# A change to a kernel

A Trainium2 kernel in raw Bass. Each change is traced through the code before it is run; then its result is given, and at the end why.

## The inputs

From the reference program:

~~~python
D_MODEL = 1024
BATCH = 1
SEQ = 1024
DEPTH = 1
MIX_WIDTH = D_MODEL
ATT_WIDTH = MIX_WIDTH // 2
RWKV_WIDTH = MIX_WIDTH - ATT_WIDTH
HD_ATT = 64
H_ATT = ATT_WIDTH // HD_ATT
HD_RWKV = 64
H_RWKV = RWKV_WIDTH // HD_RWKV
Q_LORA = 256
KV_LATENT = 128
IDX_HEADS = 8
IDX_DIM = 64
TOPK_MAX = 256
Q_BLOCK = 128
NUM_BUCKETS = 32
MAX_DISTANCE = 128
DECAY_LORA = 64
AAA_LORA = 64
GATE_LORA = 160
GN_EPS = 64e-5
ATT_COLS = Q_LORA + KV_LATENT + IDX_DIM + IDX_HEADS
RWKV_COLS = 3 * RWKV_WIDTH + DECAY_LORA + AAA_LORA + GATE_LORA
IN_COLS = ATT_COLS + RWKV_COLS
D_FF = -(-8 * D_MODEL // 768) * 256
NORM_EPS = 1e-6
CHUNK = 64
CONV_DIM = D_MODEL // 2
CONV_WIDTH = 3
N_HEADS = 8
NOPE_DIM = 64
ROPE_DIM = 32
V_DIM = 64
Q_LORA_2 = 384
KV_LORA = 256
ROPE_THETA = 10000.0
D_FF_2 = 2816
PLE_DIM = 256
EPS = 1e-6
QK_DIM = NOPE_DIM + ROPE_DIM
SPLIT_SIZES = (CONV_DIM, CONV_DIM, CONV_DIM, Q_LORA_2, KV_LORA, ROPE_DIM, D_MODEL, D_MODEL)
_drawn_inputs = setup_inputs
def setup_inputs(seed=0):
    out = dict(first_inputs(seed))
    for name, value in second_inputs(seed + 1).items():
        if name != "x":
            out[name + "_2"] = value
    return out
def setup_inputs(seed=0):
    import zlib
    import numpy as np
    out = dict(_drawn_inputs(seed))
    spreads = {}
    factors = {'ffn_post_norm': 2.845,
     'q_norm': 4.461,
     'kv_norm': 3.725,
     'idx_k_norm': 5.228,
     'w_decay_up': 8.0,
     'a0': 2.678,
     'k_k': 8.0,
     'ln_x_gain': 3.24,
     'ln_x_bias': 7.032,
     'g_q_lat_2': 8.0,
     'g_kv_lat_2': 8.0,
     'b_ffn_conv_2': 7.71}
    for name, (base, spread) in spreads.items():
        noise = np.random.default_rng([zlib.crc32(name.encode()), seed]).standard_normal(out[name].shape)
        drawn = base * np.exp(spread * noise) if base else spread * noise
        out[name] = __import__('jax').numpy.asarray(drawn.astype(out[name].dtype))
    for name, factor in factors.items():
        out[name] = (out[name] * factor).astype(out[name].dtype)
    return out
~~~

## The kernel

This version passes the check below. Parts that the changes do not touch are left out, as marked.

~~~python
import concourse.bass as bass
from concourse import mybir
import numpy as np
F = mybir.dt.float32
BF = mybir.dt.bfloat16
I32 = mybir.dt.int32
ALU = mybir.AluOpType
ACT = mybir.ActivationFunctionType
AX = mybir.AxisListType.X
MUL, ADD, SUB, MAX = ALU.mult, ALU.add, ALU.subtract, ALU.max
T, D, NT = 1024, 1024, 8
FF = 2816
NM = FF // 128
E05 = float(np.exp(np.float64(-0.5)))
NEG = -1.0e30
FILL = -3.0e38
TAKEN = -3.4e38
SLOT = 2048
NSLOT = 5
# ... lines 20 to 43 left out
    offs, at = {}, 0
# ... lines 45 to 56 left out
class Engine:
    def __init__(self, eng, sem):
        self.eng, self.sem, self.n, self.seen, self.last = eng, sem, 0, {}, None
    def wait(self, *tokens):
        for t in tokens:
            if t is None:
                continue
            if isinstance(t, list):
                self.wait(*t)
                continue
            sem, value = t
            if self.seen.get(sem.name, 0) < value:
                self.eng.wait_ge(sem, value)
                self.seen[sem.name] = value
    def __call__(self, fn, *a, w=(), chain=True, **k):
        self.wait(*w)
        if chain and self.n:
            self.wait((self.sem, self.n))
# ... lines 75 to 77 left out
    def now(self):
        return (self.sem, self.n) if self.n else None
class Tensor(Engine):
    def mm(self, out, lhsT, rhs, start, stop, w=()):
        self.wait(*w)
        self.last = self.eng.matmul(out, lhsT, rhs, start=start, stop=stop, skip_group_check=True)
    def tr(self, out, in_, ident, w=()):
        self.wait(*w)
        self.last = self.eng.transpose(out, in_, ident)
    def done(self):
        if self.last is not None:
            self.last.then_inc(self.sem, 1)
            self.n += 1
            self.last = None
        return (self.sem, self.n)
class Dma:
    def __init__(self, sem):
        self.sem, self.n = sem, 0
    def __call__(self, q, out, in_, w=()):
        q.wait(*w)
# ... lines 98 to 100 left out
def build(nc, I, out, stop=99):
# ... lines 102 to 107 left out
    PE = Tensor(nc.tensor, sem("pe"))
    V = Engine(nc.vector, sem("dve"))
    S = Engine(nc.scalar, sem("act"))
    G = Engine(nc.gpsimd, sem("pool"))
    SP = Engine(nc.sync, sem("sp"))
    dmas = []
    def dma_group(name):
        d = Dma(sem(name))
        dmas.append(d)
        return d
    tt, ts, stt, tc = nc.vector.tensor_tensor, nc.vector.tensor_scalar, nc.vector.scalar_tensor_tensor, nc.vector.tensor_copy
    ttr, tred, act = nc.vector.tensor_tensor_reduce, nc.vector.tensor_reduce, nc.scalar.activation
    gtt, gts = nc.gpsimd.tensor_tensor, nc.gpsimd.tensor_scalar
    TOTAL = 53200
    arena = nc.alloc_sbuf_tensor("arena", [128, TOTAL], F)
    psum = nc.alloc_psum_tensor("psum", [128, 4096], F)
    class Region:
        def __init__(self, a, b):
            self.at, self.end = a, b
        def take(self, *shape):
            n = int(np.prod(shape))
            assert self.at + n <= self.end, (self.at, n, self.end)
            v = arena[:, self.at:self.at + n]
            self.at += n
            if len(shape) == 2:
                v = v.rearrange("p (a b) -> p a b", a=shape[0])
            if len(shape) == 3:
                v = v.rearrange("p (a b c) -> p a b c", a=shape[0], b=shape[1])
            return v
    ring = Region(0, NSLOT * SLOT)
    gl = Region(NSLOT * SLOT, NSLOT * SLOT + 2900)
    W0, W1 = NSLOT * SLOT + 2900, TOTAL
    bank_free = [None] * 8
    bank_age = [0] * 8
    clock = [0]
    ALL = tuple(range(8))
    def take(k=1, among=ALL):
        best = None
        for a in range(0, 8, k):
            ids = list(range(a, a + k))
            if all(b in among and bank_free[b] != "held" for b in ids):
                age = max(bank_age[b] for b in ids)
                if best is None or age < best[0]:
                    best = (age, ids)
        ids = best[1]
        for b in ids:
            PE.wait(bank_free[b])
            bank_free[b] = "held"
        return psum[:, ids[0] * 512:(ids[0] + k) * 512], ids
    def free(ids, tok):
        clock[0] += 1
        for b in ids:
            bank_free[b] = tok
            bank_age[b] = clock[0]
    def together(*gens):
        live = list(gens)
        while live:
            for g in list(live):
                try:
                    next(g)
                except StopIteration:
                    live.remove(g)
            yield
    def run(*gens):
        for _ in together(*gens):
            pass
    def window(gens, depth):
        waiting, live = list(gens), []
        while waiting or live:
            if waiting and len(live) < depth:
                live.append(waiting.pop(0))
            for g in list(live):
                try:
                    next(g)
                except StopIteration:
                    live.remove(g)
            yield
# ... lines 185 to 201 stand in the diff
    def wfree(wt):
        slot_free[wt.i] = PE.done()
    flip = [0]
    def evac(dst, src, w, scale=None):
        flip[0] ^= 1
        if flip[0]:
            if scale is None:
                return V(tc, dst, src, w=w)
            return V(ts, dst, src, scale, None, MUL, w=w)
        return S(act, dst, src, ACT.Copy, scale=1.0 if scale is None else scale, w=w)
    def barrier():
        toks = [PE.done() if PE.last is not None else PE.now(), V.now(), S.now(), G.now()]
        toks += [(d.sem, d.n) for d in dmas if d.n and d not in slot_dma]
        for e in (PE, V, S, G):
            e.wait(*toks)
        return toks
    def finish():
        for d in dmas:
            if d.n:
                SP.wait((d.sem, d.n))
    ident = gl.take(128)
    cols = gl.take(112)
# ... lines 224 to 226 left out
    AB = gl.take(6, 8)
    st = gl.take(64)
    GB = gl.take(1024)
    GB2 = gl.take(1024)
# ... lines 231 to 241 left out
    pd = nc.dram_tensor("p_rows", [1025, 1536], F).ap()
    vbd = nc.dram_tensor("bias_rows", [8, 128, 1152], F)
    def bcast(row, n):
        return row.partition_broadcast(128) if len(row.shape) == 1 else row.to_broadcast([128, n])
    def flat(ap):
        while len(ap.shape) > 1:
            ap = ap.rearrange("a ... -> a ...") if False else ap.squeeze(0) if ap.shape[0] == 1 else ap
# ... lines 249 to 255 stand in the diff
    d_rows = dma_group("rows")
    C = {}
    at = [0]
# ... lines 259 to 261 left out
        C[name] = at[0]
# ... lines 263 to 284 left out
    p, ids = take(1)
# ... lines 286 to 288 left out
    tk = PE.done()
# ... lines 290 to 292 left out
    def col(name, k=0):
        return cols[:, C[name] + k:C[name] + k + 1]
    cs = ph.take(8)
    csb = ph.take(8, 128)
    th = ph.take(8)
    c8 = cols[:, C["c"]:C["c"] + 8]
    a1 = S(act, th, c8, ACT.Tanh, scale=0.5, w=[t_cols])
    V(ts, th, th, 0.5, 0.5, MUL, ADD, w=[a1])
    V(tt, cs, th, c8, MUL)
# ... lines 302 to 346 stand in the diff
        return G(gtt, dst, ss, nhalf[:, 0:shp], ALU.pow, w=[t])
    def to_hT(xt, hT, t, a, b, w):
        for half in range(2):
            p, ids = take(1)
            for k in range(4):
                kk = half * 4 + k
                PE.tr(p[:, k * 128:(k + 1) * 128], xt[:, kk * 128:(kk + 1) * 128], ident, w=w)
            tk = PE.done()
            toks = []
            for k in range(4):
                kk = half * 4 + k
                dst, src = hT[:, kk, t * 128:(t + 1) * 128], p[:, k * 128:(k + 1) * 128]
                if a is None:
# ... lines 360 to 406 stand in the diff
                PE.mm(p[:, 0:n], rhsT[:, k, t * 128:(t + 1) * 128], wt.ap[:, k, 0:n], k == 0, k == kt - 1,
                      w=[wt.tok, *w])
            tk = PE.done()
            if after is not None:
                e = after(t, p, tk)
            else:
# ... lines 413 to 460 stand in the diff
    SP.wait(*barrier())
    lo = Region(W0, W0 + 8192)
    ph = Region(P3, W1)
    muB = lo.take(1536)
    rowB = lo.take(7, 512)
# ... lines 466 to 471 left out
    d_rb(SP, rowB[:, 6, :], bcast(I["r_k"][0:1].rearrange("o h n -> o (h n)"), 512))
    d_rb(SP, muB, bcast(I["mu_shift"][0:1, 0:1536], 1536))
    for i in (2, 3, 4):
        assert slot_free[i] != "held"
        SP.wait(slot_free[i])
# ... lines 477 to 483 stand in the diff
    d_rb(SP, wlo[0:64, :], I["w_decay_up"][0])
    d_rb(SP, wlo[64:128, :], I["w_aaa_up"][0])
    d_rb(SP, wg0, I["w_gate_up"][0, 0:128, :])
    d_rb(SP, wg1[0:32, :], I["w_gate_up"][0, 128:160, :])
    mk = ph.take(1538 - 128)
    base = nc_cols["cum"][0]
# ... lines 490 to 495 left out
    sig, aa, Pi, kk, Pe, Pm, tmp = [ph.take(512) for _ in range(7)]
# ... lines 497 to 509 left out
    tmy = lo.take(512)
    PC = ph.take(8)
    sm = ph.take(6, 8)
# ... lines 513 to 522 stand in the diff
    t_all = [(d_p.sem, d_p.n), (d_st[0].sem, d_st[0].n), (d_st[1].sem, d_st[1].n)]
    raw_used, tmp_used = [None], [None]
    loads, vb_read = {}, [None, None]
# ... lines 526 to 531 left out
    def state_free(t, par, trs, tv_, s):
# ... lines 533 to 553 left out
        p, ids = take(1)
# ... lines 555 to 557 left out
        tk = PE.done()
# ... lines 559 to 562 left out
        for b in (2, 4, 8, 16, 32):
# ... lines 564 to 571 left out
            if extra:
                A, B, dst = extra.pop(0)
                V.wait(rb_read[0])
# ... lines 575 to 589 left out
        p, ids = take(1)
        for q in range(4):
            PE.mm(p[:, q * 64:(q + 1) * 64], XT[:, q, :], LV[:, q, :], q == 0, True, w=[tX, tLV])
        p2, ids2 = take(1)
# ... lines 594 to 596 left out
        tk = PE.done()
# ... lines 598 to 600 left out
        e2 = S(act, flat4(UT[s][lo_:hi_]), p2[lo_:hi_, :], ACT.Copy, w=[tk])
# ... lines 602 to 609 left out
        p2, i2 = take(1)
# ... lines 611 to 614 left out
        tk = PE.done()
# ... lines 616 to 634 left out
        p2, i2 = take(1)
        for q in range(4):
            PE.mm(p2[:, q * 2:q * 2 + 2], sig[:, q * 128:(q + 1) * 128], mask("tot"), True, True)
        tk = PE.done()
# ... lines 639 to 647 left out
        r_, k_ = mx[:, 0:512], mx[:, 512:1024]
        V(tt, kk, k_, rowB[:, 2, :], MUL)
        V(tt, tmp, kk, kk, MUL, w=[tmp_used[0]])
# ... lines 651 to 669 left out
        for src, dst, w in ((Pe, aT, va), (Pm, rT[s], vr), (kn[s], kT, vk), (bt[s], bT, g3)):
# ... lines 671 to 686 left out
    def with_state(t):
        s = t % 2
        py, iy = take(1)
# ... lines 690 to 716 left out
        for h in range(8):
            q, par = h // 2, h % 2
            PE.mm(py[:, h * 64:(h + 1) * 64], RB[s][:, par * 4 + q, :], SA[:, h * 64:(h + 1) * 64], False, False)
            PE.mm(py[:, h * 64:(h + 1) * 64], RK[s][:, par * 4 + q, :], Vt[:, h * 64:(h + 1) * 64], False, h == 7)
        tk = PE.done()
# ... lines 722 to 724 left out
        free(iy, V(tc, Y, py, w=[tk, yst[0]]))
# ... lines 726 to 737 left out
        V(tt, Y, Y, tmy, ADD, w=[gb_])
# ... lines 739 to 742 left out
        p, ids = take(1)
        for q in range(4):
            PE.tr(p[:, q * 128:(q + 1) * 128], Y[:, q * 128:(q + 1) * 128], ident, w=[v])
        tk = PE.done()
        yst[0] = tk
# ... lines 748 to 758 stand in the diff
    if stop == 3:
# ... lines 760 to 869 stand in the diff
    d_a = dma_group("attw")
    z = V(nc.vector.memset, relb[32:33, :], NEG)
    d_a(SP, wuk, I["w_uk"][0].rearrange("h c d -> c h d"))
    d_a(SP, wuv, I["w_uv"][0].rearrange("h c d -> c h d"))
    d_a(SP, relb[0:32, :], I["rel_bias"])
# ... lines 875 to 877 left out
        p, ids = take(1)
        PE.mm(p[0:8, 0:n], relb[0:33, :], oh[0:33, o:o + n], True, True, w=[t_a, z])
        tk = PE.done()
# ... lines 881 to 885 left out
    p, ids = take(1)
    for q in range(4):
        PE.tr(p[:, q * 128:(q + 1) * 128], wuk[:, 2 * q:2 * q + 2, :].rearrange("p a b -> p (a b)"), ident)
    tk = PE.done()
    e = V(tc, wukT.rearrange("p a b -> p (a b)"), p, w=[tk])
    free(ids, e)
    wt = wload(I["w_uq"][0].rearrange("r h d -> r (h d)"), 2, 512)
# ... lines 893 to 896 left out
    s1 = ph.take(4, 8)
    Lfree, pfree, ofree, qfree = [None] * 2, [None] * 2, [None] * 2, [None] * 2
    n_ = 0
    yfree = None
    def head_start(h):
        q, par = h // 2, h % 2
        t_M[h] = d_M[par](SP, Mh[par], bass.AP(vbd, h * 128 * 1152 + 127, [[1151, 128], [1, 1024]]), w=[tv, qfree[par]])
        if par == 0:
            p, ids = take(2)
# ... lines 906 to 912 stand in the diff
        p, ids = take(2)
        for half in range(2):
            PE.mm(p[:, half * 512:(half + 1) * 512], wukT[64 * par:64 * par + 64, q, :],
                  qT1[64 * par:64 * par + 64, half * 512:(half + 1) * 512], True, True, w=[eqs[0], e])
        tk = PE.done()
# ... lines 918 to 921 left out
    def head_tile(h, t, i):
        q, par = h // 2, h % 2
        if t == 0:
            head_start(h)
        W = (t + 1) * 128
        p, ids = take(2)
# ... lines 928 to 930 left out
        tk = PE.done()
        L = Lg[i][:, 0:W]
        win_ = Mh[par][:, 896 - 128 * t:896 - 128 * t + W]
        if t < 2:
            v = V(ttr, out=L, in0=p[:, 0:W], in1=win_, scale=1.0, scalar=-3e38, op0=ADD, op1=MAX,
                  accum_out=s1[:, 0, i:i + 1], w=[tk, t_M[h], Lfree[i]])
            free(ids, v)
        else:
            v = V(tt, L, p[:, 0:W], win_, ADD, w=[tk, t_M[h], Lfree[i]])
            free(ids, v)
            V(ttr, out=L, in0=L, in1=maskb[:, moff[t]:moff[t] + W], scale=1.0, scalar=-3e38, op0=ADD, op1=MAX,
              accum_out=s1[:, 0, i:i + 1])
# ... lines 943 to 948 left out
        toks = []
# ... lines 950 to 961 left out
        p, ids = take(1)
        for b in range(t + 1):
            PE.mm(p[:, 0:128], ckv[:, b, :], pT[i][:, b, :], b == 0, b == t, w=toks)
        tk = PE.done()
# ... lines 966 to 970 left out
        p, ids = take(1)
# ... lines 972 to 979 left out
    for t in range(NT):
        p, ids = take(1)
        for q in range(4):
            PE.tr(p[:, q * 128:(q + 1) * 128], ya[:, t, q * 128:(q + 1) * 128], ident, w=[yfree])
        tk = PE.done()
        e = V(tc, mixT[:, 0:4, t * 128:(t + 1) * 128], p.rearrange("p (q n) -> p q n", q=4), w=[tk])
        free(ids, e)
    if stop == 5:
        finish()
        return dict(mixT=mixT)
# ... lines 990 to 1028 stand in the diff
    hT1 = arena[:, W0:W0 + 8192].rearrange("p (a b) -> p a b", a=8)
    x1tok = post(y, GB, x_in, x1d, hT1, 2, 3, yreg, None)
    if stop == 6:
        finish()
        return dict(hT=hT1)
    def down(w_dram, fT, yv, w=()):
        toks = []
        for half in range(2):
            PE.wait(*[b for b in bank_free])
# ... lines 1038 to 1048 left out
    barrier()
    ph = Region(W0 + 8192, W1)
# ... lines 1051 to 1079 left out
    PE.wait(V.now())
    barrier()
    y = hT1
    down(I["w_ffn_down"][0], fT, y)
    barrier()
    hT2 = arena[:, W0 + 8192:W0 + 16384].rearrange("p (a b) -> p a b", a=8)
# ... lines 1086 to 1088 left out
        return dict(hT=hT2)
    SP.wait(*barrier())
    w2 = I["w_in_2"][0]
    H0 = W0 + 16384
    lo = Region(W0, W0 + 8192)
    ph = Region(H0, W1)
    obT = lo.take(4, 1024)
    qlT = lo.take(3, 1024)
    kpe = lo.take(8, 32)
    kvlT = ph.take(2, 1024)
    trig = ph.take(2, 128)
    P8 = ph.at
    lat = ph.take(8, 672)
# ... lines 1102 to 1105 left out
    invf = ph.take(16)
    ang, nn, rr = ph.take(128), ph.take(128), ph.take(128)
    d_pos = dma_group("pos")
    d_pos(SP, pos_i[0:8, :].bitcast(I32), I["positions_2"][0].rearrange("(t p) -> t p", p=128))
# ... lines 1110 to 1116 stand in the diff
    free(ids, V(tc, pos, p[:, 0:8], w=[PE.done()]))
    a3 = ang.rearrange("p (t j) -> p t j", t=8)
    V(tt, a3, pos.unsqueeze(2).to_broadcast([128, 8, 16]), invf.unsqueeze(1).to_broadcast([128, 8, 16]), MUL)
    BIG = 12582912.0
# ... lines 1121 to 1125 left out
    for i, ph0 in enumerate((0.25, 0.0)):
# ... lines 1127 to 1136 left out
        V.wait(t_trig)
    cos3 = trig[:, 0, :].rearrange("p (t j) -> p t j", t=8)
    sin3 = trig[:, 1, :].rearrange("p (t j) -> p t j", t=8)
    def lat_norm(a, n):
        x_ = lat[:, :, a:a + n]
# ... lines 1142 to 1147 left out
    for t in range(NT):
        ts_ = slice(t * 128, (t + 1) * 128)
        p, ids = take(2)
# ... lines 1151 to 1153 left out
        tk = PE.done()
        for j in range(5):
            dst = qlT[:, j, ts_] if j < 3 else kvlT[:, j - 3, ts_]
            cc = col("q_lat", j) if j < 3 else col("kv_lat", j - 3)
            if j < 4:
                e1 = V(ts, dst, p[:, j * 128:(j + 1) * 128], cc, None, MUL, w=[tk], chain=False)
            else:
                e2 = S(act, dst, p[:, j * 128:(j + 1) * 128], ACT.Copy, scale=cc, w=[tk], chain=False)
# ... lines 1162 to 1172 left out
        return dict(kpe=kpe, qlT=qlT, kvlT=kvlT)
    SP.wait(*barrier())
    ph = Region(P8, W1)
    qkb = ph.take(8, 384)
# ... lines 1177 to 1183 left out
    s1 = ph.take(4, 8)
    ob = ph.take(2, 256)
    t_cr = d_pos(SP, crn, I["c_corner"])
    SC = float(96 ** -0.5)
    Lfree, pfree = [None] * 3, [None] * 3
    for hh in range(2):
        for which in range(2):
# ... lines 1191 to 1197 stand in the diff
                q1, q2 = q4[:, :, :, 64:80], q4[:, :, :, 80:96]
                R = [ro[:, i, :].rearrange("p (t h j) -> p t h j", t=8, h=4) for i in range(4)]
                V(tt, R[0], q1, c4, MUL, w=[S.now(), PE.now()])
                V(tt, R[1], q2, s4, MUL)
# ... lines 1202 to 1205 left out
            else:
# ... lines 1207 to 1209 left out
                def split(t, p, tk):
                    pp = p.rearrange("p (h n) -> p h n", h=4)
                    a = V(tc, k4[:, t, :, 0:64], pp[:, :, 0:64], w=[tk])
                    b = S(act, Vv[:, t, :].rearrange("p (h n) -> p h n", h=4), pp[:, :, 64:128], ACT.Copy, w=[a])
# ... lines 1214 to 1220 stand in the diff
            S.wait(PE.now())
            for t in range(NT):
                p, ids = take(1)
                for h in range(4):
# ... lines 1225 to 1228 left out
            V.wait(PE.now())
            S.wait(PE.now())
            t_qk = [V.now(), S.now()]
        py_of = {}
        def head_tile2(t, h, i):
            W = (t + 1) * 128
# ... lines 1235 to 1239 left out
            L = Lg[i][:, 0:W]
            sm_ = s1[:, :, (t % 2) * 4 + h:(t % 2) * 4 + h + 1]
            v = V(ttr, out=L, in0=p[:, 0:W], in1=crn[:, 1024 - W:1024], scale=1.0, scalar=-3e38, op0=ADD, op1=MAX,
                  accum_out=sm_[:, 0, :], w=[tk, t_cr, Lfree[i]])
# ... lines 1244 to 1247 left out
            toks = []
# ... lines 1249 to 1284 left out
        PE.wait(V.now(), S.now())
    if stop == 9:
        finish()
        return dict(obT=obT)
    barrier()
    ph = Region(H0, W1)
# ... lines 1291 to 1295 left out
    def cm(wt, m, xT, kt, w=()):
        p, ids = take(2)
# ... lines 1298 to 1302 left out
    for c in range(2):
# ... lines 1304 to 1306 left out
        for m in range(2):
            q = c * 2 + m
            B = tb[m]
# ... lines 1310 to 1327 left out
    for c in range(4):
# ... lines 1329 to 1333 left out
        for m in range(2):
            q = c * 2 + m
            B = tb[m]
# ... lines 1337 to 1349 left out
        for x_ in (wga, wao, wgb, wbo):
            wfree(x_)
    t_mx = V.now()
    barrier()
# ... lines 1354 to 1358 left out
    barrier()
    V.wait(t_g)
# ... lines 1361 to 1364 left out
        return dict(hT=hT3)
    barrier()
# ... lines 1367 to 1380 left out
    for c in range(11):
        wga = wload(wf2[:, c * 256:(c + 1) * 256], 8, 256)
        wup = wload(wf2[:, 2816 + c * 256:2816 + (c + 1) * 256], 8, 256)
        for m in range(2):
            f = c * 2 + m
            B = tb[m]
# ... lines 1387 to 1398 left out
    barrier()
    y = hT3
    down(I["w_ffn_down_2"][0], fS, y)
    barrier()
    V.wait(t_g)
# ... lines 1404 to 1407 left out
        return dict(hT=hT4)
    SP.wait(*barrier())
    ph = Region(W0 + 8192, W1)
# ... lines 1411 to 1418 left out
        p, ids = take(1)
        PE.tr(p[:, 0:128], pin[:, t, 0:128], ident, w=[t_pp])
        PE.tr(p[:, 128:256], pin[:, t, 128:256], ident)
        tk = PE.done()
# ... lines 1423 to 1447 left out
    barrier()
# ... lines 1449 to 1462 left out
    table, hot, corner, _ = constants()
    arrays, I = {}, {}
    given = {n: np.ascontiguousarray(inputs[n]) for n in _SHAPES}
    given.update(c_table=table, c_hot=hot, c_corner=corner)
    for name, a in given.items():
        arrays[f"in_{name}"] = a
        I[name] = nc.dram_tensor(f"in_{name}", a.shape, mybir.dt.from_np(a.dtype), kind="ExternalInput").ap()
# ... lines 1470 to 1473 left out
~~~

## The check

Each version is built for the chip and then run in the instruction-level simulator with its race detector on. The run must end, and the outputs must be finite and agree with the reference within bounds. A version can fail by a data race, a semaphore race, a deadlock, NaN or inf, wrong values, a read of memory that it has not written, or a refusal by the build. The simulator fills memory that was never written with NaN and refuses most reads of bytes that still belong to an earlier tile.

## Change 1, to the kernel above

~~~diff
--- before.py
+++ after.py
@@ -185,17 +185,17 @@
     slot_mem = [ring.take(SLOT) for _ in range(NSLOT)]
     slot_dma = [dma_group(f"w{i}") for i in range(NSLOT)]
     slot_free = [None] * NSLOT
-    slot_at = [0]
+    slot_age = [0] * NSLOT
     slots_used = [NSLOT]
     class Weight:
         pass
     def wload(src, kt, cols):
-        i = slot_at[0]
-        slot_at[0] = (i + 1) % slots_used[0]
+        i = min((j for j in range(slots_used[0]) if slot_free[j] != "held"), key=lambda j: slot_age[j])
+        clock[0] += 1
+        slot_age[i] = clock[0]
         wt = Weight()
         wt.i = i
         wt.ap = slot_mem[i][:, 0:kt * cols].rearrange("p (k c) -> p k c", k=kt)
-        assert slot_free[i] != "held"
         wt.tok = slot_dma[i](SP, wt.ap, src.rearrange("(k p) c -> p k c", p=128), w=[slot_free[i]])
         slot_free[i] = "held"
         return wt
@@ -249,7 +249,8 @@
             if len(ap.shape) > 1 and ap.shape[0] != 1:
                 break
         return ap
-    ph = Region(W0, W1)
+    SCR = W1 - 3700
+    ph = Region(SCR, W1)
     rows = ph.take(128)
     rowsF = ph.take(2, 128)
     z0 = V(nc.vector.memset, rows, 0.0)
@@ -302,45 +303,48 @@
     t_cs = V(tc, csb, cs.unsqueeze(2).to_broadcast([128, 8, 128]))
     adaw = I["ada_w"][0]
     modc = ph.take(48)
-    prow = ph.take(2, 1024)
     nrow = ph.take(2, 1024)
     d_gb = dma_group("gb")
     tg = None
     for g, (j, nm) in enumerate(((2, "mix_post_norm"), (5, "ffn_post_norm"))):
-        d_gb(S, prow[:, g, :], bcast(I["ada_b"][0:1, j * 1024:(j + 1) * 1024], 1024))
+        d_gb(S, (GB, GB2)[g], bcast(I["ada_b"][0:1, j * 1024:(j + 1) * 1024], 1024))
         tg = d_gb(S, nrow[:, g, :], bcast(I[nm][0:1, :], 1024))
     pc, idc = take(1)
-    mark = 0
-    for j in (0, 1, 2, 3, 4, 5):
-        for q in range(4):
-            wt = wload(adaw[:, j * 1024 + q * 256:j * 1024 + (q + 1) * 256], 8, 256)
-            if j in (2, 5):
-                p, ids = take(1)
-                for k in range(8):
-                    PE.mm(p[:, 0:256], csb[:, k, :], wt.ap[:, k, :], k == 0, k == 7, w=[wt.tok, t_cs])
-                wfree(wt)
-                dst = (GB if j == 2 else GB2)[:, q * 256:(q + 1) * 256]
-                gi = 0 if j == 2 else 1
-                t1 = V(tt, dst, p[:, 0:256], prow[:, gi, q * 256:(q + 1) * 256], ADD, w=[PE.now(), tg])
-                V(tt, dst, dst, nrow[:, gi, q * 256:(q + 1) * 256], MUL)
-                free(ids, t1)
-            else:
-                for m in range(2):
-                    cc = j * 8 + q * 2 + m
+    pc2, idc2 = take(1)
+    ab = cols[:, C["ada_b"]:C["ada_b"] + 48]
+    def modulation(js):
+        for j in js:
+            for q in range(4):
+                wt = wload(adaw[:, j * 1024 + q * 256:j * 1024 + (q + 1) * 256], 8, 256)
+                if j in (2, 5):
+                    p, ids = take(1)
                     for k in range(8):
-                        PE.mm(pc[:, cc:cc + 1], wt.ap[:, k, m * 128:(m + 1) * 128], cs[:, k:k + 1],
-                              k == 0, k == 7, w=[wt.tok, t_cs])
-                wfree(wt)
-    tk = PE.done() if PE.last is not None else PE.now()
-    ab = cols[:, C["ada_b"]:C["ada_b"] + 48]
-    V(tt, modc[:, 0:16], pc[:, 0:16], ab[:, 0:16], ADD, w=[tk])
-    t1 = V(tt, modc[:, 24:40], pc[:, 24:40], ab[:, 24:40], ADD)
-    free(idc, t1)
-    for o, s, g, nm in ((0, 8, 0, "mix_pre"), (24, 32, 2, "ffn_pre")):
+                        PE.mm(p[:, 0:256], csb[:, k, :], wt.ap[:, k, :], k == 0, k == 7, w=[wt.tok, t_cs])
+                    wfree(wt)
+                    dst = (GB if j == 2 else GB2)[:, q * 256:(q + 1) * 256]
+                    gi = 0 if j == 2 else 1
+                    t1 = V(tt, dst, p[:, 0:256], dst, ADD, w=[PE.now(), tg])
+                    V(tt, dst, dst, nrow[:, gi, q * 256:(q + 1) * 256], MUL)
+                    free(ids, t1)
+                else:
+                    for m in range(2):
+                        cc = j * 8 + q * 2 + m
+                        for k in range(8):
+                            PE.mm((pc if j < 2 else pc2)[:, cc:cc + 1], wt.ap[:, k, m * 128:(m + 1) * 128], cs[:, k:k + 1],
+                                  k == 0, k == 7, w=[wt.tok, t_cs])
+                    wfree(wt)
+                    mod_tok[0] = PE.now()
+                yield
+        tk = mod_tok[0]
+        o, s, g, nm = (0, 8, 0, "mix_pre") if js[0] == 0 else (24, 32, 2, "ffn_pre")
+        t1 = V(tt, modc[:, o:o + 16], (pc if js[0] == 0 else pc2)[:, o:o + 16], ab[:, o:o + 16], ADD, w=[tk])
+        free(idc if js[0] == 0 else idc2, t1)
         V(stt, AB[:, g, :], modc[:, s:s + 8], 1.0, cols[:, C[nm]:C[nm] + 8], ADD, MUL)
-        t_ab = V(tc, AB[:, g + 1, :], modc[:, o:o + 8])
+        t_ab[0] = V(tc, AB[:, g + 1, :], modc[:, o:o + 8])
+        yield
+    t_ab, mod_tok = [None], [None]
     V(tc, AB[:, 4, :], cols[:, C["mix2"]:C["mix2"] + 8])
-    t_ab = V(tc, AB[:, 5, :], cols[:, C["ffn2"]:C["ffn2"] + 8])
+    V(tc, AB[:, 5, :], cols[:, C["ffn2"]:C["ffn2"] + 8])
     def rstd(dst, ss, n, eps, w=()):
         t = V(ts, ss, ss, 1.0 / n, eps, MUL, ADD, w=w)
         shp = ss.shape[1]
@@ -360,47 +364,64 @@
                     toks.append(V(tc, dst, src, w=[tk], chain=False) if half else S(act, dst, src, ACT.Copy, w=[tk], chain=False))
                 elif half == 0:
                     toks.append(V(ts, dst, src, AB[:, a, kk:kk + 1], AB[:, b, kk:kk + 1] if b is not None else 0.0,
-                                  MUL, ADD, w=[tk, t_ab], chain=False))
+                                  MUL, ADD, w=[tk, t_ab[0]], chain=False))
                 else:
                     toks.append(S(act, dst, src, ACT.Identity, scale=AB[:, a, kk:kk + 1],
-                                  bias=AB[:, b, kk:kk + 1] if b is not None else 0.0, w=[tk, t_ab], chain=False))
+                                  bias=AB[:, b, kk:kk + 1] if b is not None else 0.0, w=[tk, t_ab[0]], chain=False))
             free(ids, toks)
         return toks
     def fixed_free(dma, e, dst, src, w):
         return dma(e, dst, src, w=w)
-    def norm_in(xt, sq, k, w):
-        a = S(act, sq, xt, ACT.Square, accum_out=st[:, k:k + 1], w=w)
-        r = rstd(st[:, 16 + k:17 + k], st[:, k:k + 1], 1024, 1e-6, w=[a])
-        return V(ts, xt, xt, st[:, 16 + k:17 + k], None, MUL, w=[r])
     x_in = I["x"][0]
-    HT_A = W0
     hT = arena[:, W0:W0 + 8192].rearrange("p (a b) -> p a b", a=8)
-    barrier()
-    ph = Region(W0 + 8192, W1)
+    M0 = W0 + 8192
+    ph = Region(M0, SCR)
     xt = [ph.take(1024) for _ in range(3)]
     sq = ph.take(1024)
     d_x = [dma_group(f"x{i}") for i in range(3)]
     used = [None] * 3
-    for t in range(NT):
+    def x_tile(t):
         i = t % 3
-        tx = d_x[i](SP, xt[i], x_in[t * 128:(t + 1) * 128, :], w=[used[i]])
-        tn = norm_in(xt[i], sq, i, [tx])
-        to_hT(xt[i], hT, t, 0, 1, [tn])
+        tx = d_x[i](S, xt[i], x_in[t * 128:(t + 1) * 128, :], w=[used[i]])
+        yield
+        a = S(act, sq, xt[i], ACT.Square, accum_out=st[:, i:i + 1], w=[tx])
+        r = rstd(st[:, 16 + i:17 + i], st[:, i:i + 1], 1024, 1e-6, w=[a])
+        yield
+        v = V(ts, xt[i], xt[i], st[:, 16 + i:17 + i], None, MUL, w=[r])
+        to_hT(xt[i], hT, t, 0, 1, [v])
         used[i] = PE.now()
+        yield
+    run(modulation((0, 1)))
+    run(window([x_tile(t) for t in range(NT)], 3))
     if stop == 1:
         finish()
         return hT
     barrier()
-    ph = Region(W0 + 8192, W1)
-    mixT = ph.take(8, 1024)
-    att = ph.take(8, 456)
+    mixT = Region(M0, M0 + 8192).take(8, 1024)
+    spill = arena[:, M0:M0 + 4096]
+    ph = Region(M0, M0 + 8192)
+    cqT = ph.take(2, 1024)
+    ckv = ph.take(8, 128)
+    ckvT = ph.take(1024)
+    iqT = ph.take(4, 1024)
+    ph = Region(M0 + 8192, SCR)
+    scores = ph.take(4224)
     lora = ph.take(3, 1024)
     P3 = ph.at
     stage = [ph.take(8, 256) for _ in range(2)]
-    lprev = ph.take(1024)
+    rl = [ph.take(1024) for _ in range(2)]
+    lprev = rl[0]
+    ikT = ph.take(1024)
+    att = ph.take(8, 456)
+    iw = ph.take(8, 8)
+    kvB = ph.take(128)
+    ikB = ph.take(64)
+    zrow = ph.take(12)
+    ikk = rl[1].rearrange("p (t n) -> p t n", t=8)
+    sqa = stage[0]
     win = I["w_in"][0]
-    def tokens_out(wt, n, rhsT, dst_of, kt=8, w=(), scale=None, after=None):
-        toks = []
+    def tokens_out(wt, n, rhsT, dst_of, kt=8, w=(), scale=None, after=None, toks=None):
+        toks = [] if toks is None else toks
         for t in range(NT):
             p, ids = take(1)
             for k in range(kt):
@@ -413,48 +434,150 @@
                 e = evac(dst_of(t), p[:, 0:n], [tk], scale)
             free(ids, e)
             toks.append(e)
+            yield
         wfree(wt)
-        return toks
-    zrow = ph.take(1536)
+    def h8(ap):
+        return ap.rearrange("p (h n) -> p h n", h=8)
+    def b8(ap, n=64):
+        return ap.unsqueeze(2).to_broadcast([128, 8, n])
     tz = G(nc.gpsimd.memset, zrow, 0.0)
     d_p = dma_group("prows")
-    d_p(G, pd[0:1, :], zrow[0:1, :], w=[tz])
-    att_t = []
-    for c0, n in ((0, 256), (256, 200)):
-        wt = wload(win[:, c0:c0 + n], 8, n)
-        att_t += tokens_out(wt, n, hT, lambda t: att[:, t, c0:c0 + n])
-    sdone = [None, None]
+    d_p(G, pd[0].rearrange("(a b) -> a b", a=128), zrow, w=[tz])
+    d_m2 = dma_group("m2")
+    d_m2(S, kvB, bcast(I["kv_norm"][0:1, :], 128))
+    t_m2 = d_m2(S, ikB, bcast(I["idx_k_norm"][0:1, :], 64))
     d_st = [dma_group("st0"), dma_group("st1")]
-    for c in range(6):
-        wt = wload(win[:, 456 + c * 256:456 + (c + 1) * 256], 8, 256)
-        i = c % 2
-        V.wait(sdone[i])
-        S.wait(sdone[i])
-        tks = tokens_out(wt, 256, hT, lambda t: stage[i][:, t, :])
-        sdone[i] = d_st[i](G, pd[1:1025, c * 256:(c + 1) * 256].rearrange("(t p) c -> p t c", p=128), stage[i], w=tks[-2:])
-    wa = wload(win[:, 1992:2248], 8, 256)
-    wb = wload(win[:, 2248:2280], 8, 32)
-    for m, (wt, a, M) in enumerate(((wa, 0, 128), (wa, 128, 128), (wb, 0, 32))):
-        p, ids = take(2)
-        for k in range(8):
-            for half in range(2):
-                PE.mm(p[0:M, half * 512:(half + 1) * 512], wt.ap[:, k, a:a + M], hT[:, k, half * 512:(half + 1) * 512],
-                      k == 0, k == 7, w=[wt.tok])
-        tk = PE.done()
-        L = lora[0:M, m, :]
-        t1 = S(act, L, p[0:M, :], ACT.Copy, w=[tk])
-        free(ids, t1)
-        mu = cols[0:M, C["mu"] + m:C["mu"] + m + 1]
-        V(tt, lprev[0:M, 1:1024], L[:, 0:1023], L[:, 1:1024], SUB, w=[t1])
-        V(ts, lprev[0:M, 0:1], L[:, 0:1], -1.0, None, MUL)
-        v1 = V(stt, L, lprev[0:M, :], mu, L, MUL, ADD)
-        if m == 0:
-            S(act, L[0:64, :], L[0:64, :], ACT.Tanh, w=[v1])
-        else:
-            s1 = S(act, L, L, ACT.Tanh, scale=0.5, w=[v1])
-            t_lora = V(ts, L, L, 0.5, 0.5, MUL, ADD, w=[s1])
-    wfree(wa)
-    wfree(wb)
+    moff, score_done, rlfree = {}, {}, [None, None]
+    at_ = 0
+    for t in range(2, NT):
+        moff[t] = at_
+        at_ += (t + 1) * 128
+    def att_rows(wt, n, c0):
+        yield from tokens_out(wt, n, hT, lambda t: att[:, t, c0:c0 + n])
+    def seg_norm(a, n, dst, w=()):
+        x_ = att[:, :, a:a + n]
+        V(tt, sqa[:, :, 0:n], x_, x_, MUL, w=w)
+        V(tred, st[:, 0:8], sqa[:, :, 0:n], AX, ADD)
+        g = rstd(st[:, 16:24], st[:, 0:8], n, 1e-6)
+        yield
+        V(tt, dst, x_, b8(st[:, 16:24], n), MUL, w=[g])
+    def latents():
+        yield from seg_norm(0, 256, att[:, :, 0:256], w=[S.now()])
+        yield from seg_norm(256, 128, ckv)
+        V(tt, ckv, ckv, kvB.unsqueeze(1).to_broadcast([128, 8, 128]), MUL, w=[t_m2])
+        yield from seg_norm(384, 64, ikk[:, :, 0:64])
+        V(tt, ikk[:, :, 0:64], ikk[:, :, 0:64], ikB.unsqueeze(1).to_broadcast([128, 8, 64]), MUL)
+        V(tc, ikk[:, :, 64:128], ikk[:, :, 0:64])
+        v = V(ts, iw, att[:, :, 448:456], float(8 ** -0.5 * 64 ** -0.5), None, MUL)
+        for t in range(NT):
+            p, ids = take(1)
+            PE.tr(p[:, 0:128], att[:, t, 0:128], ident, w=[v])
+            PE.tr(p[:, 128:256], att[:, t, 128:256], ident)
+            p2, ids2 = take(1)
+            PE.tr(p2[:, 0:128], ckv[:, t, :], ident)
+            PE.tr(p2[:, 128:256], ikk[:, t, :], ident)
+            tk = PE.done()
+            ts_ = slice(t * 128, (t + 1) * 128)
+            V(ts, cqT[:, 0, ts_], p[:, 0:128], col("q_norm", 0), None, MUL, w=[tk], chain=False)
+            e1 = V(ts, cqT[:, 1, ts_], p[:, 128:256], col("q_norm", 1), None, MUL, chain=False)
+            S(act, ckvT[:, ts_], p2[:, 0:128], ACT.Copy, w=[tk], chain=False)
+            e2 = S(act, ikT[:, ts_], p2[:, 128:256], ACT.Copy, chain=False)
+            free(ids, e1)
+            free(ids2, e2)
+            yield
+        t_lat = [e1, e2]
+        wt = wload(I["w_idx_q"][0].rearrange("r h d -> r (h d)"), 2, 512)
+        for q in range(4):
+            p, ids = take(2)
+            for k in range(2):
+                for half in range(2):
+                    PE.mm(p[:, half * 512:(half + 1) * 512], wt.ap[:, k, q * 128:(q + 1) * 128],
+                          cqT[:, k, half * 512:(half + 1) * 512], k == 0, k == 1, w=[wt.tok, t_lat])
+            tk = PE.done()
+            e = evac(iqT[:, q, :], p, [tk])
+            free(ids, e)
+            yield
+        t_iq = [V.now(), S.now()]
+        wfree(wt)
+        n_ = 0
+        for t in range(2, NT):
+            W = (t + 1) * 128
+            a = scores[:, moff[t]:moff[t] + W]
+            for h in range(8):
+                q, par, i = h // 2, h % 2, h % 2
+                p, ids = take(2)
+                for o in range(0, W, 512):
+                    n = min(512, W - o)
+                    PE.mm(p[:, o:o + n], iqT[64 * par:64 * par + 64, q, t * 128:(t + 1) * 128],
+                          ikT[64 * par:64 * par + 64, o:o + n], True, True, w=[t_iq])
+                tk = PE.done()
+                s = S(act, rl[i][:, 0:W], p[:, 0:W], ACT.Relu, w=[tk, rlfree[i]])
+                free(ids, s)
+                if h == 0:
+                    v = V(ts, a, rl[i][:, 0:W], iw[:, t, 0:1], None, MUL, w=[s])
+                else:
+                    v = V(stt, a, rl[i][:, 0:W], iw[:, t, h:h + 1], a, MUL, ADD, w=[s])
+                rlfree[i] = v
+                yield
+            dgl = a[:, t * 128:(t + 1) * 128]
+            score_done[t] = G(nc.gpsimd.affine_select, out=dgl, in_=dgl, compare_op=ALU.is_ge, fill=FILL, base=0,
+                              pattern=[[-1, 128]], channel_multiplier=1, w=[v])
+            yield
+    def rkv_rows():
+        sdone = [None, None]
+        for c in range(6):
+            wt = wload(win[:, 456 + c * 256:456 + (c + 1) * 256], 8, 256)
+            i = 1 - c % 2
+            V.wait(sdone[i])
+            S.wait(sdone[i])
+            if c == 1:
+                V.wait(t_norms[0])
+                S.wait(t_norms[0])
+            tks = []
+            yield from tokens_out(wt, 256, hT, lambda t: stage[i][:, t, :], toks=tks)
+            sdone[i] = d_st[i](G, pd[1:1025, c * 256:(c + 1) * 256].rearrange("(t p) c -> p t c", p=128), stage[i],
+                               w=tks[-2:])
+    def lora_rows():
+        wa = wload(win[:, 1992:2248], 8, 256)
+        wb = wload(win[:, 2248:2280], 8, 32)
+        for m, (wt, a, M) in enumerate(((wa, 0, 128), (wa, 128, 128), (wb, 0, 32))):
+            p, ids = take(2)
+            for k in range(8):
+                for half in range(2):
+                    PE.mm(p[0:M, half * 512:(half + 1) * 512], wt.ap[:, k, a:a + M],
+                          hT[:, k, half * 512:(half + 1) * 512], k == 0, k == 7, w=[wt.tok])
+            tk = PE.done()
+            L = lora[0:M, m, :]
+            t1 = S(act, L, p[0:M, :], ACT.Copy, w=[tk])
+            free(ids, t1)
+            mu = cols[0:M, C["mu"] + m:C["mu"] + m + 1]
+            V(tt, lprev[0:M, 1:1024], L[:, 0:1023], L[:, 1:1024], SUB, w=[t1, S.now()])
+            V(ts, lprev[0:M, 0:1], L[:, 0:1], -1.0, None, MUL)
+            v1 = V(stt, L, lprev[0:M, :], mu, L, MUL, ADD)
+            if m == 0:
+                S(act, L[0:64, :], L[0:64, :], ACT.Tanh, w=[v1])
+            else:
+                s1 = S(act, L, L, ACT.Tanh, scale=0.5, w=[v1])
+                V(ts, L, L, 0.5, 0.5, MUL, ADD, w=[s1])
+            yield
+        wfree(wa)
+        wfree(wb)
+    t_norms = [None]
+    run(lora_rows())
+    w1, w2_ = wload(win[:, 0:256], 8, 256), wload(win[:, 256:456], 8, 200)
+    run(att_rows(w1, 256, 0), att_rows(w2_, 200, 256))
+    t_norms[0] = None
+    lat = latents()
+    for _ in range(4):
+        next(lat)
+    t_norms[0] = V.now()
+    def weights_of_rows():
+        yield from rkv_rows()
+        yield from modulation((3, 4, 2, 5))
+    run(lat, weights_of_rows())
+    d_sp = dma_group("spill")
+    lat_d = nc.dram_tensor("latents", [128, 4096], F).ap()
+    t_sp = d_sp(SP, lat_d, spill, w=[PE.now(), V.now(), S.now()])
     if stop == 2:
         finish()
         return dict(att=att, lora=lora)
@@ -477,7 +600,6 @@
     V.wait(slot_free[2], slot_free[3], slot_free[4])
     spare = Region(2 * SLOT, 5 * SLOT)
     slots_used[0] = 2
-    slot_at[0] = 0
     wlo = ph.take(512)
     wg0 = ph.take(512)
     wg1 = ph.take(512)
@@ -513,10 +635,6 @@
     bon = ph.take(2, 8)
     t_h2 = V(nc.vector.memset, H2, 0.0)
     d_raw, d_prev = dma_group("raw"), dma_group("prev")
-    def h8(ap):
-        return ap.rearrange("p (h n) -> p h n", h=8)
-    def b8(ap, n=64):
-        return ap.unsqueeze(2).to_broadcast([128, 8, n])
     def flat4(ap):
         return ap.rearrange("p q n -> p (q n)")
     idb = ident.unsqueeze(1).to_broadcast([128, 4, 128])
@@ -748,11 +866,24 @@
         e = S(act, mixT[:, 4:8, t * 128:(t + 1) * 128], p.rearrange("p (q n) -> p q n", q=4), ACT.Copy, w=[tk])
         free(ids, e)
         yield
+    def best256():
+        for t in range(NT - 1, 1, -1):
+            a = scores[:, moff[t]:moff[t] + (t + 1) * 128]
+            for it in range(32):
+                V(nc.vector.max, m8, a, w=[score_done[t]])
+                V(nc.vector.match_replace, a, m8, a, TAKEN)
+                yield
+    m8 = gl.take(8)
     hst, bont, yst = [t_h2], [None], [None]
     loads[0] = rows_in(0)
-    run(before_state(0))
+    best = best256()
+    def with_best(*gens):
+        for _ in together(*gens):
+            next(best, None)
+    with_best(before_state(0))
     for t in range(NT):
-        run(with_state(t), *([before_state(t + 1)] if t + 1 < NT else []))
+        with_best(with_state(t), *([before_state(t + 1)] if t + 1 < NT else []))
+    run(best)
     slots_used[0] = 5
     for i in (2, 3, 4):
         slot_free[i] = [PE.now(), V.now(), S.now(), G.now()]
@@ -760,110 +891,22 @@
         finish()
         return dict(mixT=mixT)
     SP.wait(*barrier())
-    ph = Region(P3 - 3072, W1)
-    lo = Region(W0, W0 + 8192)
-    cqT = lo.take(2, 1024)
-    ckv = lo.take(8, 128)
-    ckvT = lo.take(1024)
-    ikT = lo.take(1024)
-    iw = lo.take(8, 8)
-    kvB = lo.take(128)
-    ikB = lo.take(64)
-    ikk = lo.take(8, 128)
+    ph = Region(W0, W0 + 8192)
+    cqT = ph.take(2, 1024)
+    ckv = ph.take(8, 128)
+    ckvT = ph.take(1024)
+    t_sp = d_sp(SP, arena[:, W0:W0 + 4096], lat_d, w=[t_sp])
+    wuk = ph.take(8, 64)
+    wukT = ph.take(4, 128)
+    wuv = ph.take(8, 64)
     maskb = ph.take(2112).bitcast(BF)
-    P4 = ph.at
-    sqa = ph.take(8, 256)
-    iqT = ph.take(4, 1024)
-    sc = [ph.take(1024) for _ in range(2)]
-    rl = [ph.take(1024) for _ in range(2)]
-    m8 = ph.take(8)
-    rlfree = [None, None]
-    d_m2 = dma_group("m2")
-    d_m2(SP, kvB, bcast(I["kv_norm"][0:1, :], 128))
-    t_m2 = d_m2(SP, ikB, bcast(I["idx_k_norm"][0:1, :], 64))
-    def seg_norm(a, n, dst, w=()):
-        x_ = att[:, :, a:a + n]
-        V(tt, sqa[:, :, 0:n], x_, x_, MUL, w=w)
-        V(tred, st[:, 0:8], sqa[:, :, 0:n], AX, ADD)
-        g = rstd(st[:, 16:24], st[:, 0:8], n, 1e-6)
-        return V(tt, dst, x_, b8(st[:, 16:24], n), MUL, w=[g])
-    seg_norm(0, 256, att[:, :, 0:256])
-    seg_norm(256, 128, ckv, )
-    V(tt, ckv, ckv, kvB.unsqueeze(1).to_broadcast([128, 8, 128]), MUL, w=[t_m2])
-    seg_norm(384, 64, ikk[:, :, 0:64])
-    V(tt, ikk[:, :, 0:64], ikk[:, :, 0:64], ikB.unsqueeze(1).to_broadcast([128, 8, 64]), MUL)
-    V(tc, ikk[:, :, 64:128], ikk[:, :, 0:64])
-    v = V(ts, iw, att[:, :, 448:456], float(8 ** -0.5 * 64 ** -0.5), None, MUL)
-    for t in range(NT):
-        p, ids = take(1)
-        PE.tr(p[:, 0:128], att[:, t, 0:128], ident, w=[v])
-        PE.tr(p[:, 128:256], att[:, t, 128:256], ident)
-        p2, ids2 = take(1)
-        PE.tr(p2[:, 0:128], ckv[:, t, :], ident)
-        PE.tr(p2[:, 128:256], ikk[:, t, :], ident)
-        tk = PE.done()
-        ts_ = slice(t * 128, (t + 1) * 128)
-        V(ts, cqT[:, 0, ts_], p[:, 0:128], col("q_norm", 0), None, MUL, w=[tk], chain=False)
-        e1 = V(ts, cqT[:, 1, ts_], p[:, 128:256], col("q_norm", 1), None, MUL, chain=False)
-        S(act, ckvT[:, ts_], p2[:, 0:128], ACT.Copy, w=[tk], chain=False)
-        e2 = S(act, ikT[:, ts_], p2[:, 128:256], ACT.Copy, chain=False)
-        free(ids, e1)
-        free(ids2, e2)
-    t_lat = [e1, e2]
-    wt = wload(I["w_idx_q"][0].rearrange("r h d -> r (h d)"), 2, 512)
-    for q in range(4):
-        p, ids = take(2)
-        for k in range(2):
-            for half in range(2):
-                PE.mm(p[:, half * 512:(half + 1) * 512], wt.ap[:, k, q * 128:(q + 1) * 128],
-                      cqT[:, k, half * 512:(half + 1) * 512], k == 0, k == 1, w=[wt.tok, t_lat])
-        tk = PE.done()
-        e = evac(iqT[:, q, :], p, [tk])
-        free(ids, e)
-        t_iq = [V.now(), S.now()]
-    wfree(wt)
-    moff = {}
-    at_ = 0
     for t in range(2, NT):
-        W = (t + 1) * 128
-        moff[t] = at_
-        a = sc[t % 2]
-        for h in range(8):
-            q, par = h // 2, h % 2
-            p, ids = take(2)
-            for o in range(0, W, 512):
-                n = min(512, W - o)
-                PE.mm(p[:, o:o + n], iqT[64 * par:64 * par + 64, q, t * 128:(t + 1) * 128],
-                      ikT[64 * par:64 * par + 64, o:o + n], True, True, w=[t_iq])
-            tk = PE.done()
-            r_ = rl[h % 2]
-            s = S(act, r_[:, 0:W], p[:, 0:W], ACT.Relu, w=[tk, rlfree[h % 2]])
-            free(ids, s)
-            if h == 0:
-                V(ts, a[:, 0:W], r_[:, 0:W], iw[:, t, 0:1], None, MUL, w=[s])
-            else:
-                v = V(stt, a[:, 0:W], r_[:, 0:W], iw[:, t, h:h + 1], a[:, 0:W], MUL, ADD, w=[s])
-            rlfree[h % 2] = V.now()
-        dgl = a[:, t * 128:(t + 1) * 128]
-        g = G(nc.gpsimd.affine_select, out=dgl, in_=dgl, compare_op=ALU.is_ge, fill=FILL, base=0,
-              pattern=[[-1, 128]], channel_multiplier=1, w=[v])
-        V.wait(g)
-        for it in range(32):
-            V(nc.vector.max, m8, a[:, 0:W])
-            V(nc.vector.match_replace, a[:, 0:W], m8, a[:, 0:W], TAKEN)
-        V(ts, maskb[:, at_:at_ + W], a[:, 0:W], TAKEN, NEG, ALU.not_equal, MUL)
-        at_ += W
-    if stop == 4:
-        finish()
-        return dict(maskb=maskb, moff=moff, ckvT=ckvT)
-    SP.wait(*barrier())
-    ph = Region(P4, W1)
+        a_, b_ = moff[t], moff[t] + (t + 1) * 128
+        V(ts, maskb[:, a_:b_], scores[:, a_:b_], TAKEN, NEG, ALU.not_equal, MUL)
+    ph = Region(M0 + 8192 + 4224, W1)
     qa = [ph.take(1024) for _ in range(2)]
     Mh = [ph.take(1024) for _ in range(2)]
     ya = ph.take(8, 512)
-    wuk = ph.take(8, 64)
-    wukT = ph.take(4, 128)
-    wuv = ph.take(8, 64)
     relb = ph.take(8)
     oh = ph.take(1152)
     vb = ph.take(1152)
@@ -906,7 +949,7 @@
             for k in range(2):
                 for half in range(2):
                     PE.mm(p[:, half * 512:(half + 1) * 512], wt.ap[:, k, q * 128:(q + 1) * 128],
-                          cqT[:, k, half * 512:(half + 1) * 512], k == 0, k == 1, w=[wt.tok])
+                          cqT[:, k, half * 512:(half + 1) * 512], k == 0, k == 1, w=[wt.tok, t_sp])
             tk = PE.done()
             eqs[0] = V(tc, qT1, p, w=[tk])
             free(ids, eqs[0])
@@ -990,39 +1033,50 @@
     def wide_out(w_dram, rhsT, y, w=()):
         for c in range(4):
             wt = wload(w_dram[:, c * 256:(c + 1) * 256], 8, 256)
-            tokens_out(wt, 256, rhsT, lambda t: y[:, t, c * 256:(c + 1) * 256], w=w)
-    d_xs = [dma_group("xs0"), dma_group("xs1")]
-    d_xo = [dma_group("xo0"), dma_group("xo1")]
+            run(tokens_out(wt, 256, rhsT, lambda t: y[:, t, c * 256:(c + 1) * 256], w=w))
+    d_xs = [dma_group(f"xs{i}") for i in range(3)]
+    d_xo = [dma_group(f"xo{i}") for i in range(3)]
     def post(y, gb, xsrc, xdst, hdst, a, b, reg, src_tok):
-        xb = [reg.take(1024) for _ in range(2)]
-        sqq = reg.take(1024)
+        xb = [reg.take(1024) for _ in range(3)]
+        sqq = [reg.take(1024) for _ in range(3)]
         b0 = barrier()
-        busy = [b0, b0]
-        wtok = []
-        for t in range(NT):
-            i = t % 2
-            tx = d_xs[i](SP, xb[i], xsrc[t * 128:(t + 1) * 128, :], w=[busy[i], src_tok])
-            s = S(act, sqq, y[:, t, :], ACT.Square, accum_out=st[:, t:t + 1])
+        busy = [b0] * 3
+        loaded, wtok = {}, []
+        def load(t):
+            loaded[t] = d_xs[t % 3](G, xb[t % 3], xsrc[t * 128:(t + 1) * 128, :], w=[busy[t % 3], src_tok])
+        def tile(t):
+            i = t % 3
+            if t == 0:
+                load(0)
+                load(1)
+                load(2)
+            s = S(act, sqq[i], y[:, t, :], ACT.Square, accum_out=st[:, t:t + 1])
             r = rstd(st[:, 16 + t:17 + t], st[:, t:t + 1], 1024, 1e-6, w=[s])
+            yield
             V(stt, y[:, t, :], y[:, t, :], st[:, 16 + t:17 + t], gb, MUL, MUL, w=[r])
-            v = V(tt, xb[i], xb[i], y[:, t, :], ADD, w=[tx])
-            if xdst is not None:
-                w1 = d_xo[i](G, xdst[t * 128:(t + 1) * 128, :], xb[i], w=[v])
-                wtok.append(w1)
-                busy[i] = w1
+            v = V(tt, xb[i], xb[i], y[:, t, :], ADD, w=[loaded[t]])
+            w1 = d_xo[i](SP, xdst[t * 128:(t + 1) * 128, :], xb[i], w=[v])
+            wtok.append(w1)
+            busy[i] = w1
             if hdst is not None:
                 if a is not None:
-                    s = S(act, sqq, xb[i], ACT.Square, accum_out=st[:, 32 + t:33 + t], w=[v])
+                    s = S(act, sqq[i], xb[i], ACT.Square, accum_out=st[:, 32 + t:33 + t], w=[v])
                     r = rstd(st[:, 48 + t:49 + t], st[:, 32 + t:33 + t], 1024, 1e-6, w=[s])
+                    yield
                     vn = V(ts, y[:, t, :], xb[i], st[:, 48 + t:49 + t], None, MUL, w=[r])
                     to_hT(y[:, t, :], hdst, t, a, b, [vn])
-                    busy[i] = [w1, V.now(), S.now()]
+                    busy[i] = [w1, vn]
                 else:
+                    yield
                     to_hT(xb[i], hdst, t, None, None, [v])
                     busy[i] = [w1, PE.now()]
-        return wtok[-2:]
+            if t + 3 < NT:
+                load(t + 3)
+            yield
+        run(window([tile(t) for t in range(NT)], 2))
+        return wtok[-3:]
     SP.wait(*barrier())
-    yreg = Region(P3 - 3072, W1)
+    yreg = Region(M0 + 8192, W1)
     y = yreg.take(8, 1024)
     wide_out(I["w_out"][0], mixT, y)
     barrier()
@@ -1110,7 +1164,7 @@
     t_pos = d_pos(SP, invf, csrc("inv"))
     for o, n in ((0, 256), (256, 256), (512, 160)):
         wt = wload(w2[:, 1536 + o:1536 + o + n], 8, n)
-        tokens_out(wt, n, hT2, lambda t: lat[:, t, o:o + n])
+        run(tokens_out(wt, n, hT2, lambda t: lat[:, t, o:o + n]))
     v = V(tc, pos_f[0:8, :], pos_i[0:8, :].bitcast(I32), w=[t_pos])
     p, ids = take(1)
     PE.tr(p[:, 0:8], pos_f[0:8, :], ident[0:8, 0:8], w=[v])
@@ -1191,7 +1245,7 @@
             if which == 0:
                 wq = I["w_q_up_2"][0][:, hh * 384:(hh + 1) * 384]
                 wt = wload(wq, 3, 384)
-                tokens_out(wt, 384, qlT, lambda t: qkb[:, t, :], kt=3, w=[V.now(), S.now()])
+                run(tokens_out(wt, 384, qlT, lambda t: qkb[:, t, :], kt=3, w=[V.now(), S.now()]))
                 q4 = qkb.rearrange("p t (h n) -> p t h n", h=4)
                 c4 = cos3.unsqueeze(2).to_broadcast([128, 8, 4, 16])
                 s4 = sin3.unsqueeze(2).to_broadcast([128, 8, 4, 16])
@@ -1214,7 +1268,7 @@
                     return [a, b]
                 V.wait(PE.now())
                 S.wait(PE.now())
-                tokens_out(wt, 512, kvlT, None, kt=2, after=split)
+                run(tokens_out(wt, 512, kvlT, None, kt=2, after=split))
                 v = V(tc, k4[:, :, :, 64:96], kpe.unsqueeze(2).to_broadcast([128, 8, 4, 32]), w=[S.now()])
             dst = qT if which == 0 else kT2
             V.wait(PE.now())
~~~

### Trace

1. The hunks in order.
- `wload` picks the oldest slot that is not held (`slot_age`, `clock`).
- The setup scratch moves to `Region(SCR, W1)` with `SCR = W1 - 3700`.
- `prow` is dropped and the bias lands in GB/GB2. `modulation` becomes a generator using banks `pc` and `pc2`; `t_ab` becomes a list.
- `x_tile` becomes a generator and the barrier before it is removed. A new layout starts at M0; `tokens_out` becomes a generator.
- `latents` and `rkv_rows` are interleaved, `zrow` shrinks to 12 words, and a spill to `lat_d` is added.
- `slot_at` is removed and `h8`/`b8` move up.
- `best256` is interleaved with the state loop, `m8` comes from `gl`.
- The spill is reloaded at W0, `maskb` is built from `scores`, and the attention region moves.
- `t_sp` is added to the `cqT` matmul.
- `post` uses three buffers and `window(…, 2)`.
- The remaining `tokens_out` calls are wrapped in `run`.

2. Addresses, in words. W0 = 10240 + 2900 = 13140, M0 = 21332, SCR = 53200 − 3700 = 49500.

3. Does the scratch fit 3700? The printed takes are rows 128, rowsF 256, cs 8, csb 1024, th 8, modc 48 and nrow 2048, which sum to 3520 words (14080 of 14800 bytes). Any takes in lines 259 to 292 are left out.

4. Does `Region(M0 + 8192, SCR)` fit? It holds 49500 − 29524 = 19976 words. The takes are scores 4224, lora 3072, stage 4096, rl 2048, ikT 1024, att 3648, iw 64, kvB 128, ikB 64 and zrow 12. They sum to 18380, leaving 1596 words (6384 bytes). The widths (3+…+8)·128 = 33·128 = 4224 match `scores`. The first region takes 2048+1024+1024+4096 = 8192, an exact fit.

5. Later regions. The old P3 was 21332+8192+3648+3072 = 36244 and the new P3 is 29524+4224+3072 = 36820, so `Region(P3, W1)` shrinks from 16956 to 16380 words. Most of its takes are left out, so the total cannot be formed. After the state loop the W0 region takes 4096+512+512+512+2112 = 7744 ≤ 8192. The region from 33748 has 19452 words. The old one from P4 = 35284 had 17916 and also carried the 1536 words of wuk, wukT and wuv, so it has room. `yreg` has 23676 words and takes 8192+6144. The `reg` of the later `post` calls is left out.

6. PSUM holding. `pc2` stays held until `modulation((3, 4, 2, 5))` ends. If `pc` and `pc2` are adjacent, one pair or two are blocked. No generator yields while holding a bank, so `take(2)` still finds a free pair. In `pc2`, each column's group of eight matmuls finishes before the next `start`. The Trainium skill (PSUM — Partial Sum Buffer) states that a start clears the written-bits of the bank, not the data, so columns 24..39 remain readable. `mod_tok[0]` is set after j = 4, q = 3 and covers them.

7. Does removing the barrier expose xt? xt and sq lie in `Region(M0, SCR)`, disjoint from the scratch, and nothing printed writes them earlier. The window runs t0 load; t0 square, t1 load; t0 finish (sets `used[0]`), t1 square, t2 load. In the fourth round t3 is not admitted, since three are live, so its load comes later and waits on `used[0]`. The shared `sq` is chained on ScalarE. For `st[:, i]`, the square of t3 waits on its load, which waits on PE of t0, which waited on `v` and so on `r`. This step is closed by `w=[used[i]]`.

8. `sqa = stage[0]` against `rkv_rows`. c = 0 writes stage[1] and c = 1 writes stage[0]. The four `next(lat)` calls stop at: the yield in norm 1, in norm 2, in norm 3, and the first transposes tile. All `sqa` uses therefore precede `t_norms[0] = V.now()`, and both engines wait for it at c == 1. At c = 2, stage[1] waits on `sdone[1]`. The token pair `tks[-2:]` could be on one engine if `flip` is disturbed by the `iqT` evacuations.

9. Testing that flip. Rounds 1 to 7 carry latents tiles t = 1..7 and round 8 carries q = 0. rkv c = 0 tile t falls in round t+1. Round 7 has rkv tile 6 on engine A. Round 8 has iqT q0 on B, then rkv tile 7 on A. So `tks[-2:]` for c = 0 are both on A, and tiles 1, 3 and 5 were evacuated on B. The GpSimd DMA is issued in round 9 with only those two tokens. Is B's tile 5 still ordered before it? The iqT q0 matmuls wait on `t_lat = [e1, e2]`. These are VectorE and ScalarE instructions of round 7, issued after tile 5's evacuation in round 6. Tile 7's matmuls follow on PE, and its evacuation waits on `tk`. Both are `chain=False`, but a counted wait to value n on the engine's semaphore includes the increment of tile 5's instruction. The edge holds through PE. For c ≥ 1 the last two tiles fall after round 11 and alternate.

10. `rl` aliases. `lprev = rl[0]` and `ikk = rl[1]`. The first Relu into `rl[0]` waits on `tk` of matmuls that waited on `t_iq`, which contains `V.now()` and so covers `lprev`. The Relu into `rl[1]` follows PE's earlier transposes of `ikk` through the counted `tk`. The `ikk` writes touch no lora data.

11. `w=[S.now()]` in `latents` is evaluated at the first `next`, after the `att` evacuations, so `att` is ordered. `affine_select` waits on `v` of h = 7, and `best256` waits on `score_done[t]`.

12. Does the state phase overwrite live data? `mixT[:, 4:8]` is M0+4096.., the dead `iqT`. The spill covers M0..M0+4096, which is cqT, ckv and ckvT. The spill read is covered by `barrier()`, because `d_sp` is in `dmas`. The late modulation reads scratch above SCR before that same barrier. `scores` and `lora` lie below P3.

13. Slots with `slots_used = 2`. The selection ranges over slots 0 and 1 only. In the down and gating loops at most four are held out of five.

14. Who orders the reload? `t_sp = d_sp(SP, arena[:, W0:W0+4096], lat_d, …)` follows `SP.wait(*barrier())`. The `cqT` matmul waits on `t_sp`, and the later PE reads of `ckvT` and `ckv` follow it. The removed second `SP.wait(*barrier())` guarded `qa`, `Mh`, `relb` and wuk; the first barrier now covers their old users. `maskb` is written and read on chained VectorE. Its values are unchanged: TAKEN maps to 0 and everything else to NEG.

15. `post` with depth 2. Tile 0 loads all three buffers. `load(t+3)` is issued after `busy[i]` is final. `busy = [w1, vn]` covers the square through `r`. For hdst = hT1 at W0, `y` lies elsewhere in the first call. In the call with `y = hT1` the destination is hT2, which is also disjoint. The GpSimd queue waiting on `busy` before the next `pow` cannot cycle, since `w1` and `vn` depend only on earlier work. `wtok[-3:]` covers the three `xo` semaphores, and each has one transfer in flight. The first stt reads GB through the barrier.

16. Weighing. No printed line gives a certain fault. The open risks are the shrunk `Region(P3, W1)` and the later `reg` sizes, both left out, then the `gl` room for `m8`. The riskiest new access is the c = 0 store of stage[1], closed only by `w=[wt.tok, t_lat]` on the `iqT` matmuls. The forecast is a pass.

Verdict before the run: it passes the check (chance of passing: 62 in 100).

### Result

The version passed the check.

## Why change 1 passed

A near version failed with a data race:

~~~text
RaceCondition: Single-core race (core 0)
WRITE(arena) without proper synchronization with prior op READ(arena) which is DVE instruction #1641, but this WRITE is only synchronized with DVE instructions through #1640. The current op is SDMA packets on SWDGE queue 0 (qPoolDynamic) engines 0,1,2,3,4,5,6,7,8,9,10,11,12,13,14,15 (#11 on engine 0).
[cut]
~~~

From that version to this one:

~~~diff
--- before.py
+++ after.py
@@ -1050,8 +1050,7 @@
                 load(0)
                 load(1)
+                load(2)
             s = S(act, sqq[i], y[:, t, :], ACT.Square, accum_out=st[:, t:t + 1])
             r = rstd(st[:, 16 + t:17 + t], st[:, t:t + 1], 1024, 1e-6, w=[s])
-            if t + 2 < NT:
-                load(t + 2)
             yield
             V(stt, y[:, t, :], y[:, t, :], st[:, 16 + t:17 + t], gb, MUL, MUL, w=[r])
@@ -1072,4 +1071,6 @@
                     to_hT(xb[i], hdst, t, None, None, [v])
                     busy[i] = [w1, PE.now()]
+            if t + 3 < NT:
+                load(t + 3)
             yield
         run(window([tile(t) for t in range(NT)], 2))
~~~

The weakest place is the reload of `xb[i]` in `post`. `load` reads `busy[t % 3]` when it is called, so from `busy` the DMA waits only on what the list holds at that moment. This rule comes from the code. The Trainium skill (DMA: Bandwidth & Descriptors) adds that DMA engines wait on no semaphore; any semaphore wait happens on the issuing sequencer before dispatch.

In the near version `load(t + 2)` stood in the first segment. With `window(..., 2)`, round 2 runs tile 0's second segment, which sets `busy[0] = w1`. Tile 1's first segment then calls `load(3)` into `xb[0]`. Tile 0's `vn = V(ts, y[:, t, :], xb[i], ...)` is issued only in round 3, so nothing orders that read against the write. Tiles 3 and 5 repeat the pattern (not run).

The message names only a write on qPoolDynamic and a read by DVE #1641. The write is this load: it is issued from `G` into the arena, and the diff between the two versions moves nothing else. #1640 is likely the VectorE instruction in tile 1's `rstd`, on which `G` had just waited for its `pow`. #1641 is likely `vn`, the next VectorE instruction.

In this version `load(t + 3)` comes after `busy[i] = [w1, vn]`, or `[w1, PE.now()]`, or `w1` alone when `hdst` is None and the store is the last reader, in the tile that owns the buffer. It therefore waits on the store and the last reader. `load(2)` at `t == 0` waits on `b0`.

On a chip. No chip run of this version is shown, and a pass in the simulator leaves that open.

The trace in hindsight. Step 15 decided it: "`load(t+3)` is issued after `busy[i]` is final". Step 16 ranked the stage[1] store as riskiest, but the near version broke at this load.

Step 6 has one false sentence and one loose one. "No generator yields while holding a bank": `modulation` yields on every `q` trip with `pc` or `pc2` held. "One pair or two are blocked": `pc` is freed before `lora_rows` calls `take(2)`, so only `pc2` blocks a pair when a pair is asked for. Two pairs can be blocked only until `modulation((0, 1))` ends, and that generator calls no `take(2)`.

The sums of steps 2 to 5 and the rounds of steps 7 to 9 recount correctly. Steps 3, 5, 13, 14 (`ckvT` reads) and 15 (later `post` calls) rested on left-out lines. The pass settles the space doubts: scratch, `Region(P3, W1)`, later `reg`, `m8`.

To carry over. When a loop becomes interleaved generators and a prefetch reads a mutable token list such as `busy`, run the rounds by hand and write down what the list holds at each `load` call. The tokens in it must already cover every reader of that buffer.
